# A change to a kernel

A Trainium2 kernel in raw Bass for eight cores. Each change is traced through the code before it is run; then its result is given, and at the end why.

## The inputs

From the reference program:

~~~python
D_MODEL = 2048
BATCH = 4
SEQ = 2048
DEPTH = 1
N_META = 16
S5_WIDTH = 1024
S5_GROUP = 16
S5_GROUPS = S5_WIDTH // S5_GROUP
S5_STATE = 64
N_DIR = 2
CONV_WIDTH = 1024
CONV_K = 3
FFN_HIDDEN = ((math.ceil(8 * D_MODEL / 3) + 255) // 256) * 256
IN_COLS = S5_WIDTH + 3 * CONV_WIDTH + 2 * D_MODEL
RMS_EPS = 1e-6
DT_MIN = 1e-3
DT_MAX = 1e-1
LAM_RE_MAX = -1e-4
kernel_name = 'hybrid_s5_shortconv_gated_encoder_block'
def setup_inputs(seed: int = 0) -> dict:
    key = jax.random.key(seed)
    ks = jax.random.split(key, 32)
    f32 = jnp.float32
    G, P, Q = S5_GROUPS, S5_STATE, S5_GROUP
    def nrm(k, shape, scale):
        return jax.random.normal(k, shape, f32) * scale
    x = nrm(ks[0], (BATCH, SEQ, D_MODEL), 1.0)
    meta = nrm(ks[1], (N_META, D_MODEL), 1.0)
    g_mix_pre = 1.0 + nrm(ks[2], (DEPTH, D_MODEL), 0.02)
    g_mix_post = 1.0 + nrm(ks[3], (DEPTH, D_MODEL), 0.02)
    g_ffn_pre = 1.0 + nrm(ks[4], (DEPTH, D_MODEL), 0.02)
    g_ffn_post = 1.0 + nrm(ks[5], (DEPTH, D_MODEL), 0.02)
    w_in = nrm(ks[6], (DEPTH, D_MODEL, IN_COLS), D_MODEL ** -0.5)
    gate_b = nrm(ks[7], (DEPTH, 2 * D_MODEL), 0.01)
    n_idx = jnp.arange(P, dtype=f32)
    lam_re = -0.5 + nrm(ks[8], (DEPTH, N_DIR, G, P), 0.01)
    lam_im = math.pi * n_idx + nrm(ks[9], (DEPTH, N_DIR, G, P), 0.01)
    log_dt = jax.random.uniform(ks[10], (DEPTH, N_DIR, G), f32,
                                math.log(DT_MIN), math.log(DT_MAX))
    b_re = nrm(ks[11], (DEPTH, N_DIR, G, P, Q), (2.0 * Q) ** -0.5)
    b_im = nrm(ks[12], (DEPTH, N_DIR, G, P, Q), (2.0 * Q) ** -0.5)
    c_re = nrm(ks[13], (DEPTH, N_DIR, G, Q, P), (2.0 * P) ** -0.5)
    c_im = nrm(ks[14], (DEPTH, N_DIR, G, Q, P), (2.0 * P) ** -0.5)
    d_skip = nrm(ks[15], (DEPTH, S5_WIDTH), 1.0)
    w_glu = nrm(ks[16], (DEPTH, S5_WIDTH, S5_WIDTH), S5_WIDTH ** -0.5)
    b_glu = nrm(ks[17], (DEPTH, S5_WIDTH), 0.01)
    w_s_up = nrm(ks[18], (DEPTH, S5_WIDTH, D_MODEL), S5_WIDTH ** -0.5)
    conv_w = nrm(ks[19], (DEPTH, CONV_K, CONV_WIDTH), CONV_K ** -0.5)
    conv_b = nrm(ks[20], (DEPTH, CONV_WIDTH), 0.01)
    w_c_up = nrm(ks[21], (DEPTH, CONV_WIDTH, D_MODEL), CONV_WIDTH ** -0.5)
    w_o = nrm(ks[22], (DEPTH, D_MODEL, D_MODEL), D_MODEL ** -0.5)
    w_ffn_in = nrm(ks[23], (DEPTH, D_MODEL, 2 * FFN_HIDDEN), D_MODEL ** -0.5)
    w_ffn_out = nrm(ks[24], (DEPTH, FFN_HIDDEN, D_MODEL), FFN_HIDDEN ** -0.5)
    return {'x': x, 'meta': meta, 'g_mix_pre': g_mix_pre, 'g_mix_post': g_mix_post,
            'g_ffn_pre': g_ffn_pre, 'g_ffn_post': g_ffn_post, 'w_in': w_in, 'gate_b': gate_b,
            'lam_re': lam_re, 'lam_im': lam_im, 'log_dt': log_dt, 'b_re': b_re, 'b_im': b_im,
            'c_re': c_re, 'c_im': c_im, 'd_skip': d_skip, 'w_glu': w_glu, 'b_glu': b_glu,
            'w_s_up': w_s_up, 'conv_w': conv_w, 'conv_b': conv_b, 'w_c_up': w_c_up,
            'w_o': w_o, 'w_ffn_in': w_ffn_in, 'w_ffn_out': w_ffn_out}
~~~

## The kernel

This version passes the check below. Parts that the changes do not touch are left out, as marked.

~~~python
import math
from contextlib import ExitStack
import numpy as np
import ml_dtypes
import concourse.bass as bass
import concourse.mybir as mybir
from concourse.ap import AP
from concourse.bass_utils import run_bass_kernel_spmd
F32 = mybir.dt.float32
BF16 = mybir.dt.bfloat16
I32 = mybir.dt.int32
ALU = mybir.AluOpType
AF = mybir.ActivationFunctionType
D = 2048
NTOK = 1024
NROW = 2080
NCH = 260
FFN = 5632
NFC = FFN // 128
TWO_PI = 2.0 * math.pi
SIN_S = 1.0 - 1e-5
NCORES = 8
LO = 16512
HI = 229376
NPOS = (130, 258)
EARLY = (1, 3, 5, 7, 9, 11)
TABLE_SET = {AF.Sqrt: "sqrt", AF.Exp: "exp", AF.Gelu_apprx_tanh: "gelu", AF.Sin: "silu", AF.Tanh: "silu", AF.Silu: "silu"}
def mk(v, dims, off=0):
    return AP(v.tensor, v.offset + off, [list(v.ap[0])] + [list(d) for d in dims])
class Op:
    def __init__(self, idx, eng, fns, cost, deps, prio, dma, slot, table, lag):
        self.idx, self.eng, self.fns, self.cost, self.deps = idx, eng, fns, cost, deps
        self.prio, self.dma, self.slot, self.table, self.lag = prio, dma, slot, table, lag
        self.is_output = False
class Sched:
    ENG = ("pe", "act", "dve", "pool", "sp")
    DMA_RATE = 330e3
    BASE = {"A": 0, "S": 100000, "M": 300000}
    BASE_D = {"pe": 200000, "act": 50000, "dve": 50000, "pool": 50000, "sp": 50000}
    def __init__(self, nc, stack):
        self.nc, self.stack = nc, stack
        self.eng = {"pe": nc.tensor, "act": nc.scalar, "dve": nc.vector, "pool": nc.gpsimd, "sp": nc.sync}
        self.ops = []
        self.last_w, self.readers, self.seen = {}, {}, set()
        self.inherit, self.touch, self.tiles = {}, {}, []
        self.stream = "A"
        self.sub = None
    def tile(self, name, shape, dtype, addr):
        nbytes = int(np.prod(shape[1:])) * (2 if dtype == BF16 else 4)
        lo, hi = addr, addr + nbytes
        assert LO + hi <= HI, ("SBUF overflow", name, hi)
        assert name not in self.touch, name
        self.inherit[name] = [n for (n, a, b) in self.tiles if a < hi and lo < b]
        self.touch[name] = set()
        self.tiles.append((name, lo, hi))
        return self.nc.alloc_sbuf_tensor_at(name, list(shape), dtype, offset=LO + addr)
    def add(self, eng, fns, cost, reads, writes, dma=None, slot=None, table=None, lag=0.0, early=0):
        idx = len(self.ops)
        deps = set()
        for k in list(reads) + list(writes):
            tn = k[0] if isinstance(k, tuple) else k
            if k not in self.seen:
# ... lines 63 to 81 left out
        for k in writes:
            self.last_w[k] = idx
            self.readers[k] = []
        base = self.BASE_D[eng] if self.stream == "D" else self.BASE[self.stream]
        prio = ((base + self.sub if self.sub is not None else base) - early, idx)
        self.ops.append(Op(idx, eng, fns, cost, deps, prio, dma, slot, table, lag))
        return self.ops[-1]
    def order(self):
        n = len(self.ops)
        users = [[] for _ in range(n)]
        left = [0] * n
        for o in self.ops:
            left[o.idx] = len(o.deps)
            for d in o.deps:
                users[d].append(o.idx)
# ... lines 97 to 106 left out
        self.start_at = at
        while len(out) < n:
            best = None
            for e in self.ENG:
                if not ready[e]:
                    continue
                t = max(free[e], min(at[i] for i in ready[e]))
                i = min((i for i in ready[e] if at[i] <= t + 1e-9), key=lambda i: self.ops[i].prio)
                if best is None or t < best[0]:
                    best = (t, i, e)
# ... lines 117 to 140 left out
    def emit(self):
        seq = self.order()
        sem = {e: self.stack.enter_context(self.nc.semaphore("s_" + e)) for e in self.ENG}
# ... lines 144 to 147 left out
        def wait(e, src, val):
            if src == e and e == "pe":
                return
            if src not in cnt:
                val = dcnt[src]
            if known[e].get(src, 0) >= val:
                return
            known[e][src] = val
            self.eng[e].wait_ge(sem[src] if src in cnt else dsem[src], val)
        for i in seq:
# ... lines 158 to 165 left out
            if o.dma is not None:
                if o.slot not in dsem:
                    dsem[o.slot] = self.stack.enter_context(self.nc.semaphore("d_" + o.slot))
# ... lines 169 to 178 left out
        for o in self.ops:
            if o.is_output:
                wait("sp", o.slot, 16)
        self.n_sems = len(dsem) + len(cnt)
    def dma(self, q, out, in_, nbytes, slot, reads=(), writes=(), is_output=False, lag=0.0):
        o = self.add(q, [lambda e: e.dma_start(out=out, in_=in_)], 1.0 if q == "pool" else 0.4, reads, writes, dma=nbytes, slot=slot, lag=lag)
        o.is_output = is_output
    def mms(self, items, reads, writes, lag=0.0):
        def one(o, l, r, st, sp):
            return lambda e: e.matmul(o, lhsT=l, rhs=r, start=st, stop=sp)
        fns = [one(*it[:5]) for it in items]
        self.add("pe", fns, sum(max(0.06, it[5] / 2400.0 + 0.0025) for it in items), reads, writes, lag=lag)
    def transposes(self, items, reads, writes, early=100000):
        def one(o, i, idn):
            return lambda e: e.transpose(out=o, in_=i, identity=idn)
        self.add("pe", [one(*it) for it in items], 0.08 * len(items), reads, writes, early=early)
    def act(self, out, in_, func, n, reads, writes, bias=0.0, scale=1.0, accum=None):
        ap = (not isinstance(bias, float)) + (not isinstance(scale, float))
        cost = 0.19 + 0.09 * ap + n / 1200.0 + (0.19 if accum is not None else 0.0)
        kw = {} if accum is None else {"accum_out": accum}
        if func == AF.Copy and isinstance(scale, float) and scale == 1.0:
            fn = lambda e: e.copy(out=out, in_=in_)
        elif isinstance(bias, float) and bias == 0.0:
            fn = lambda e: e.activation(out=out, in_=in_, func=func, scale=scale, **kw)
        else:
            fn = lambda e: e.activation(out=out, in_=in_, func=func, bias=bias, scale=scale, **kw)
        self.add("act", [fn], cost, reads, writes, table=TABLE_SET.get(func))
    def tt(self, out, a, b, op, n, reads, writes, f=1.0):
        self.add("dve", [lambda e: e.tensor_tensor(out=out, in0=a, in1=b, op=op)], (n * f + 151) / 960.0, reads, writes)
    def stt(self, out, in0, scalar, in1, op0, op1, n, reads, writes):
        self.add("dve", [lambda e: e.scalar_tensor_tensor(out=out, in0=in0, scalar=scalar, in1=in1, op0=op0, op1=op1)],
                 (n + 151) / 960.0, reads, writes)
    def ts(self, out, in0, s1, s2, op0, op1, n, reads, writes, f=0.5):
        if s2 is None:
            fn = lambda e: e.tensor_scalar(out=out, in0=in0, scalar1=s1, scalar2=None, op0=op0)
        else:
            fn = lambda e: e.tensor_scalar(out=out, in0=in0, scalar1=s1, scalar2=s2, op0=op0, op1=op1)
        self.add("dve", [fn], (n * f + 151) / 960.0, reads, writes)
    def scan(self, out, d0, d1, n, reads, writes):
        self.add("dve", [lambda e: e.tensor_tensor_scan(out=out, data0=d0, data1=d1, initial=0.0, op0=ALU.mult, op1=ALU.add)],
                 (2 * n + 151) / 960.0, reads, writes)
    def copy(self, out, in_, n, reads, writes, f=1.0):
        self.add("dve", [lambda e: e.tensor_copy(out=out, in_=in_)], (n * f + 151) / 960.0, reads, writes)
    def memset(self, out, val, reads, writes):
        self.add("dve", [lambda e: e.memset(out, val)], 0.07, reads, writes)
    def recip(self, out, in_, reads, writes):
        self.add("dve", [lambda e: e.reciprocal(out=out, in_=in_)], 0.17, reads, writes)
    def rsum(self, out, in_, reads, writes):
        self.add("dve", [lambda e: e.tensor_reduce(out=out, in_=in_, axis=mybir.AxisListType.X, op=ALU.add)], 0.17, reads, writes)
def build_nc():
    nc = bass.Bass("TRN2", target_bir_lowering=False)
    with ExitStack() as stack:
        S = Sched(nc, stack)
        _program(nc, S)
        S.emit()
    print("model", round(S.model_end, 1), "us,", S.n_sems, "semaphores")
    return nc
def _program(nc, S):
    def din(name, shape, dt=F32):
        return nc.dram_tensor(name, list(shape), dt, kind="ExternalInput").ap()
    def scratch(name, shape, dt):
        return nc.dram_tensor(name, list(shape), dt, kind="Internal").ap()
    xseq = din("xseq", [NROW, D])
    lam_d = din("lam", [128, 192])
    pB_d = din("pB", [8, 128, 512])
    vecs_d = din("vecs", [128, 136])
    cf_d = din("cf", [128, 1412])
    cb_d = din("cb", [128, 448], BF16)
    gains_d = din("gains", [4, 128, D])
    w_in = din("w_in", [64, 128, 16 * 128])
    w_glu = din("w_glu", [128, 8 * 1024])
    w_s_up = din("w_s_up", [16, 128, 8 * 128])
    w_c_up = din("w_c_up", [16, 128, 8 * 128])
    w_o = din("w_o", [4, 128, 16 * 512])
    w_fi = din("w_ffn_in", [88, 128, 16 * 128])
    w_fo = din("w_ffn_out", [16, 128, 11 * 512])
    out_d = nc.dram_tensor("out", [NTOK, D], F32, kind="ExternalOutput").ap()
    u_d = scratch("u_d", [2, 8, 128, 8 * 130], BF16)
    g_d = scratch("g_d", [8, 128, 8 * 128], BF16)
    yc_d = scratch("yc_d", [16, 128, NTOK], F32)
    gs_d = scratch("gs_d", [16, 128, NTOK], F32)
    hs_d = scratch("hs_d", [NTOK, D], F32)
    ps = [nc.alloc_psum_tensor("ps%d" % i, [128, 512], F32) for i in range(8)]
    pools = {"s": [0, 1, 2, 3], "d": [4, 5, 6, 7], "all": list(range(8))}
    rr = {"s": 0, "d": 0, "all": 0}
    def bank(p):
        i = pools[p][rr[p] % len(pools[p])]
        rr[p] += 1
        return ps[i], ("ps", i)
    def flat(ap):
        n = len(ap.ap) - 1
        names = "abcdef"[:n]
        return ap.rearrange("p " + " ".join(names) + " -> p (" + " ".join(names) + ")")
    cb = S.tile("cb", [128, 448], BF16, 0)
    kpos = S.tile("kpos", [128, 260], F32, 896)
    vecs = S.tile("vecs", [128, 136], F32, 1952)
    hb = S.tile("hb", [128, 40], F32, 2496)
    small = S.tile("small", [128, 64], F32, 2656)
    identb = cb[:, 0:128]
    I2b = cb[:, 128:192]
    masks = (cb[:, 192:320], cb[:, 320:448])
    V_GB, V_BGLU, V_CW, V_CB, V_DSK = 0, 32, 40, 64, 72
    hT = S.tile("hT", [128, 16, 1026], BF16, 3072)
    XIN = [S.tile("xin%d" % i, [128, D], F32, 35904 + 8192 * i) for i in range(3)]
    gpre = S.tile("gpre", [128, D], F32, 60480)
    XS = [S.tile("xs%d" % i, [128, D], BF16, 68672 + 4096 * i) for i in range(2)]
    wus = S.tile("wus", [128, 8, 16, 128], BF16, 76864)
    hTf = S.tile("hTf", [128, 16, 512], BF16, 109632)
    ubuf = S.tile("ubuf", [128, 8, 8, 130], BF16, 126016)
    uedge = S.tile("uedge", [128, 8, 32], BF16, 142656)
    hTe = S.tile("hTe", [128, 16, 32], BF16, 143168)
    tiles = [("own", t) for t in range(4)] + [("edge", 0)] + [("own", t) for t in range(4, 8)] + [("far", t) for t in range(8)]
    def load_x(i):
        kind, t = tiles[i]
        xb, key = XIN[i % 3], ("xin%d" % (i % 3),)
        slot = "xin%d" % (i % 3)
        if kind == "edge":
            S.dma("sp", xb[0:16, :], xseq[0:16, :], 131072, slot, writes=[key + (0,)])
            S.dma("sp", xb[16:32, :], xseq[NROW - 16:NROW, :], 131072, slot, writes=[key + (1,)])
        else:
            r0 = 16 + 128 * t + (1024 if kind == "far" else 0)
            S.dma("sp", xb[:], xseq[r0:r0 + 128, :], 1048576, slot, writes=[key + (0,), key + (1,)])
    expo = S.tile("expo", [128, 18 * 64], F32, 159808)
    lam = S.tile("lam_s", [128, 192], F32, 207552)
    for i in range(3):
        load_x(i)
        if i == 0:
            S.dma("sp", cb[:], cb_d, 114688, "cb", writes=["cb"])
            S.dma("sp", gpre[:], gains_d[0], 1048576, "gpre", writes=["gpre"])
            S.dma("sp", lam[:], lam_d, 98304, "lam", writes=["lam_s"])
            S.dma("sp", expo[:], cf_d[:, 0:1152], 589824, "expo", writes=["expo"])
            S.dma("sp", vecs[:], vecs_d, 69632, "vecs", writes=["vecs"])
            S.dma("sp", kpos[:], cf_d[:, 1152:1412], 133120, "kpos", writes=["kpos"])
    for m in range(8):
        S.dma("pool", flat(wus[:, m, :, :]), w_in[m], 1048576, "wus%d" % m, writes=[("wus", m)])
    def norm(i):
        kind, t = tiles[i]
        P = 32 if kind == "edge" else 128
        xb, xk = XIN[i % 3], [("xin%d" % (i % 3), 0), ("xin%d" % (i % 3), 1)]
        xs, sk = XS[i % 2], ("xs%d" % (i % 2),)
        sc, ck = small[0:P, i:i + 1], ("small", i)
        S.act(xs[0:P, :], xb[0:P, :], AF.Square, D, xk, [sk, ck], accum=sc)
        S.act(sc, sc, AF.Sqrt, 1, [ck], [ck], bias=1e-6, scale=1.0 / D)
        S.recip(sc, sc, [ck], [ck])
        S.stt(xs[0:P, :], xb[0:P, :], sc, gpre[0:P, :], ALU.mult, ALU.mult, D, xk + [ck, "gpre"], [sk])
    def trans(i):
        kind, t = tiles[i]
        xs, sk = XS[i % 2], ("xs%d" % (i % 2),)
        if kind == "edge":
            pb, pk = bank("d")
            pv = pb[:, 0:256].bitcast(BF16)
            S.transposes([(pv[:, k * 32:(k + 1) * 32], xs[0:32, k * 128:(k + 1) * 128], identb[0:32, 0:32]) for k in range(16)],
                         [sk, "cb"], [pk])
            S.copy(hTe[:], pv.rearrange("p (a b) -> p a b", a=16), 512, [pk], ["hTe"])
            S.copy(hT[:, :, 1024:1025], hTe[:, :, 15:16], 16, ["hTe"], [("hT", 8)])
            return
        for h in range(2):
            pb, pk = bank("d")
            pv = pb[:].bitcast(BF16)
            S.transposes([(pv[:, k * 128:(k + 1) * 128], xs[:, (8 * h + k) * 128:(8 * h + k + 1) * 128], identb) for k in range(8)],
                         [sk, "cb"], [pk])
            src = pv.rearrange("p (a b) -> p a b", a=8)
            if kind == "own":
                dst, dk = hT[:, 8 * h:8 * h + 8, 128 * t:128 * t + 128], ("hT", t)
            else:
                dst, dk = hTf[:, 8 * h:8 * h + 8, 128 * (t % 4):128 * (t % 4) + 128], ("hTf", t % 4)
            if h == 0:
                S.act(dst, src, AF.Copy, 1024, [pk], [dk + (h,)])
            else:
                S.copy(dst, src, 1024, [pk], [dk + (h,)], f=0.5)
        if kind == "far" and t == 0:
            S.copy(hT[:, :, 1025:1026], hTf[:, :, 0:1], 16, [("hTf", 0, 0), ("hTf", 0, 1)], [("hT", 9)])
    def uproj(src, keys, blk, far):
        off = 0 if far else 2
        for m in range(8):
            pb, pk = bank("d")
            S.mms([(pb[:, 0:512], wus[:, m, k, :], src[:, k, :], k == 0, k == 15, 512) for k in range(16)],
                  [("wus", m)] + keys, [pk])
            S.act(ubuf[:, m, 4 * blk:4 * blk + 4, off:off + 128], pb[:].rearrange("p (j n) -> p j n", j=4), AF.Copy, 512,
                  [pk], [("ubuf", m, blk)])
            if blk == 1:
                uout(m, far)
    def uout(m, far):
        S.dma("act", u_d[far, m], flat(ubuf[:, m, :, :]), 266240, "uo%d" % (m % 4), reads=[("ubuf", m, 0), ("ubuf", m, 1), ("ubuf", m, 2)],
              writes=[("u_d", m, far)])
    def uedge_copy(far):
        src = mk(uedge[:], [[32, 8], [1, 8], [8, 2]], off=16 * far)
        dst = mk(ubuf[:], [[1040, 8], [130, 8], [1, 2]], off=128 * far)
        S.copy(dst, src, 128, ["uedge"], [("ubuf", m, 2) for m in range(8)])
    norm(0)
    for i in range(len(tiles)):
        if i + 1 < len(tiles):
            norm(i + 1)
        if i + 3 < len(tiles):
            load_x(i + 3)
        trans(i)
        if i in (3, 8):
            blk = 0 if i == 3 else 1
            uproj(hT[:, :, 512 * blk:512 * blk + 512], [("hT", t, h) for t in range(4 * blk, 4 * blk + 4) for h in range(2)], blk, 0)
        if i == 4:
            pb, pk = bank("d")
            for m in range(8):
                S.mms([(pb[:, 32 * m:32 * m + 32], wus[:, m, k, :], hTe[:, k, :], k == 0, k == 15, 32) for k in range(16)],
                      [("wus", m), "hTe"], [pk])
            S.copy(flat(uedge[:]), pb[:, 0:256], 256, [pk], ["uedge"])
            uedge_copy(0)
        if i == 8:
            uedge_copy(1)
        if i in (12, 16):
            uproj(hTf[:, :, :], [("hTf", t, h) for t in range(4) for h in range(2)], (i - 12) // 4, 1)
    S.stream = "S"
    tbK = S.tile("tbK", [128, 2, 18 * 64], F32, 146496)
    wtab = S.tile("wtab", [128, 2, 8 * 64], F32, 155712)
    sm = S.tile("sm", [128, 16, 64], F32, 208320)
    TT = [S.tile("tt%d" % i, [128, 18 * 64], F32, 172672 + 4608 * i) for i in range(6)]
    qi = S.tile("qi", [128, 18 * 64], I32, 172672 + 4608 * 6)
    halfpi = small[:, 63:64]
    S.memset(halfpi, math.pi / 2, [], [("small", 63)])
    LRE, LIM, LDT = lam[:, 0:64], lam[:, 64:128], lam[:, 128:192]
    (s_lr, s_dt, s_ldt, s_th, s_zr, s_zi, s_den, s_t1, s_t2, s_t3, s_rho, s_phi) = range(12)
    def sv(i):
        return sm[:, i, :]
    def sk(i):
        return ("sm", i)
    NT = 18 * 64
    def range_reduce(r, x, q, n, keys):
        rk, xk, qk = keys
        S.ts(q, x, 1.0 / TWO_PI, None, ALU.mult, None, n, [xk], [qk])
        S.stt(r, q, -TWO_PI, x, ALU.mult, ALU.add, n, [qk, xk], [rk])
    S.ts(sv(s_lr), LRE, -1e-4, None, ALU.min, None, 64, ["lam_s"], [sk(s_lr)])
    S.act(sv(s_dt), LDT, AF.Exp, 64, ["lam_s"], [sk(s_dt)])
    S.tt(sv(s_ldt), sv(s_lr), sv(s_dt), ALU.mult, 64, [sk(s_lr), sk(s_dt)], [sk(s_ldt)])
    S.tt(sv(s_th), LIM, sv(s_dt), ALU.mult, 64, ["lam_s", sk(s_dt)], [sk(s_th)])
    v3 = lambda t: t.rearrange("p (m n) -> p m n", m=18)
    bc18 = lambda v: mk(v, [[0, 18], [1, 64]])
    ARG, EE, SS, CC, T1, T2 = [t[:] for t in TT]
    K_ = ["tt%d" % i for i in range(6)]
# ... lines 416 to 419 left out
    S.act(SS, T1, AF.Sin, NT, [K_[4]], [K_[2]], scale=SIN_S)
    S.act(T2, T1, AF.Abs, NT, [K_[4]], [K_[5]])
    S.act(CC, T2, AF.Sin, NT, [K_[5], ("small", 63)], [K_[3]], bias=halfpi, scale=-SIN_S)
    ARE, AIM = tbK[:, 0, :], tbK[:, 1, :]
# ... lines 424 to 429 left out
    S.tt(sv(s_den), sv(s_t1), sv(s_t2), ALU.add, 64, [sk(s_t1), sk(s_t2)], [sk(s_den)])
    S.recip(sv(s_den), sv(s_den), [sk(s_den)], [sk(s_den)])
    S.ts(sv(s_t3), are1, -1.0, None, ALU.add, None, 64, [kr], [sk(s_t3)])
    S.tt(sv(s_t1), sv(s_t3), sv(s_lr), ALU.mult, 64, [sk(s_t3), sk(s_lr)], [sk(s_t1)])
    S.tt(sv(s_t2), aim1, LIM, ALU.mult, 64, [ki, "lam_s"], [sk(s_t2)])
    S.tt(sv(s_zr), sv(s_t1), sv(s_t2), ALU.add, 64, [sk(s_t1), sk(s_t2)], [sk(s_zr)])
    S.tt(sv(s_zr), sv(s_zr), sv(s_den), ALU.mult, 64, [sk(s_zr), sk(s_den)], [sk(s_zr)])
    S.tt(sv(s_t1), aim1, sv(s_lr), ALU.mult, 64, [ki, sk(s_lr)], [sk(s_t1)])
    S.tt(sv(s_t2), sv(s_t3), LIM, ALU.mult, 64, [sk(s_t3), "lam_s"], [sk(s_t2)])
    S.tt(sv(s_zi), sv(s_t1), sv(s_t2), ALU.subtract, 64, [sk(s_t1), sk(s_t2)], [sk(s_zi)])
    S.tt(sv(s_zi), sv(s_zi), sv(s_den), ALU.mult, 64, [sk(s_zi), sk(s_den)], [sk(s_zi)])
    z8 = lambda i: mk(sv(i), [[0, 8], [1, 64]])
    m8 = lambda v: v.rearrange("p (m n) -> p m n", m=8)
    anr, ani = m8(ARE[:, 512:1024]), m8(AIM[:, 512:1024])
    t1v, t2v = m8(T1[:, 0:512]), m8(T2[:, 0:512])
    WR, WI = wtab[:, 0, :], wtab[:, 1, :]
    S.tt(t1v, anr, z8(s_zr), ALU.mult, 512, [kr, sk(s_zr)], [K_[4]])
    S.tt(t2v, ani, z8(s_zi), ALU.mult, 512, [ki, sk(s_zi)], [K_[5]])
    S.tt(m8(WR), t1v, t2v, ALU.subtract, 512, [K_[4], K_[5]], [("wtab", 0)])
    S.tt(t1v, anr, z8(s_zi), ALU.mult, 512, [kr, sk(s_zi)], [K_[4]])
    S.tt(t2v, ani, z8(s_zr), ALU.mult, 512, [ki, sk(s_zr)], [K_[5]])
    S.tt(m8(WI), t1v, t2v, ALU.add, 512, [K_[4], K_[5]], [("wtab", 1)])
    S.act(sv(s_rho), EE[:, 1024:1088], AF.Copy, 64, [K_[1]], [sk(s_rho)])
    S.ts(sv(s_t1), sv(s_th), 8.0, 2 * TWO_PI, ALU.mult, ALU.add, 64, [sk(s_th)], [sk(s_t1)])
    range_reduce(sv(s_phi), sv(s_t1), qi[:, 0:64], 64, (sk(s_phi), sk(s_t1), "qi"))
    S.ts(hb[:], vecs[:, 0:40], 0.5, None, ALU.mult, None, 40, ["vecs"], ["hb"])
    PT = S.tile("ptmp", [128, 2, 1024], F32, 159808)
    Wt = S.tile("Wt", [128, 2, 8, 128], BF16, 168000)
    M1 = [S.tile("M1_%d" % i, [128, 2, 8, 128], BF16, 172672 + 4096 * i) for i in range(2)]
    Mst = [S.tile("Mst%d" % i, [128, 2, 2, 4, 128], BF16, 180864 + 4096 * i) for i in range(2)]
    Vst = [S.tile("Vst%d" % i, [128, 2, 2, 4, 128], BF16, 189056 + 4096 * i) for i in range(2)]
    tA = S.tile("trA", [128, 1032], F32, 197248)
    tB = S.tile("trB", [128, 1032], I32, 201376)
    pB = S.tile("pB", [128, 4, 128], F32, 205504)
    def prep1(b):
        p = b % 2
        S.dma("sp", flat(pB[:]), pB_d[b], 262144, "pB", writes=["pB"])
        cc = lambda i: mk(pB[:, i, :], [[16, 8], [0, 8], [1, 16]])
        aa = lambda v: mk(v, [[1, 8], [64, 8], [0, 16]], off=8 * b)
        v4 = lambda v: v.rearrange("p (a b c) -> p a b c", a=8, b=8)
        ta, tb = PT[:, 0, :], PT[:, 1, :]
        ka, kb = ("ptmp", 0), ("ptmp", 1)
        w0, w1 = ("wtab", 0), ("wtab", 1)
        m1 = lambda i: flat(M1[p][:, i, :, :])
        ww = lambda i: flat(Wt[:, i, :, :])
        BR, BI, CR, CI = range(4)
        S.tt(v4(ta), cc(BR), aa(WR), ALU.mult, 1024, ["pB", w0], [ka])
        S.tt(v4(tb), cc(BI), aa(WI), ALU.mult, 1024, ["pB", w1], [kb])
        S.tt(ww(0), ta, tb, ALU.subtract, 1024, [ka, kb], [("Wt", 0)])
        S.tt(v4(ta), cc(BI), aa(WR), ALU.mult, 1024, ["pB", w0], [ka])
        S.tt(v4(tb), cc(BR), aa(WI), ALU.mult, 1024, ["pB", w1], [kb])
        S.tt(ww(1), ta, tb, ALU.add, 1024, [ka, kb], [("Wt", 1)])
        S.tt(v4(ta), cc(CR), aa(ARE), ALU.mult, 1024, ["pB", kr], [ka])
# ... lines 483 to 487 left out
    def prep2(b):
        p = b % 2
        WK = [("Wt", 0), ("Wt", 1)]
        MK = [("M1_%d" % p, 0), ("M1_%d" % p, 1)]
        for d in range(2):
            bs = [bank("s") for _ in range(2)]
            items = []
            for gq in range(4):
# ... lines 496 to 502 left out
            for hh in range(2):
                mkey = ("Mst%d" % p, d, hh)
                dst = Mst[p][:, d, hh, :, :]
                S.act(flat(dst), bs[hh][0][:], AF.Copy, 512, [bs[hh][1]], [mkey])
                S.tt(dst, dst, mk(masks[d], [[0, 4], [1, 128]]), ALU.mult, 512, [mkey, "cb"], [mkey], f=0.5)
            bs = [bank("s") for _ in range(2)]
            items = []
            for gq in range(4):
# ... lines 511 to 517 left out
            for hh in range(2):
                S.act(flat(Vst[p][:, d, hh, :, :]), bs[hh][0][:], AF.Copy, 512, [bs[hh][1]], [("Vst%d" % p, d, hh)])
    UB = [S.tile("Ub%d" % i, [128, 8, NCH], BF16, 57408 + 4160 * i) for i in range(2)]
    Xt = S.tile("Xt", [128, 2064], F32, 82112)
    Pt = S.tile("Pt", [128, 2064], F32, 82112 + 8256)
    Qt = S.tile("Qt", [128, 2064], F32, 82112 + 16512)
    CO = [S.tile("CO0", [128, 520], F32, 106880), S.tile("CO1", [128, 1032], F32, 108960)]
    SN = [S.tile("SN0", [128, 1040], F32, 113088), S.tile("SN1", [128, 2064], F32, 117248)]
    RH = [S.tile("RH0", [128, 520], F32, 125504), S.tile("RH1", [128, 1032], F32, 127584)]
    Gt = S.tile("Gt", [128, 2, 2, 4, 128], BF16, 131712)
    yt = S.tile("yt", [128, 8, 128], F32, 135808)
    GO = [S.tile("go%d" % i, [128, 8, 128], BF16, 139904 + 2048 * i) for i in range(2)]
    def load_u(b):
        ub = UB[b % 2]
        for far in range(2):
            for j in range(8):
                src = u_d[far, b].rearrange("(g c) (j n) -> j c g n", g=8, j=8)[j]
                S.dma("sp", ub[16 * j:16 * j + 16, :, 130 * far:130 * far + 130], src, 33280, "ub%d%d" % (far, b % 2), reads=[("u_d", b, far)],
                      writes=[("Ub%d" % (b % 2), j, far)])
    def ukeys(b):
        return [("Ub%d" % (b % 2), j, far) for j in range(8) for far in range(2)]
    def trig(b, d):
        NP = NPOS[d]
        W = 4 * NP
# ... lines 542 to 544 left out
        TK = [("trA", gq) for gq in range(4)]
# ... lines 546 to 555 left out
    def scan_stage(b, d):
        p = b % 2
        NP = NPOS[d]
        W = 4 * NP
        n0 = b * 8 + d * 4
        for gq in range(4):
            bs = [bank("s") for _ in range(2)]
            items = []
            for hh in range(2):
# ... lines 565 to 572 left out
        XK = [("Xt", ri, gq) for ri in range(2) for gq in range(4)]
        PK = [("Pt", 0), ("Pt", 1)]
        SK = [("SN%d" % d, 0), ("SN%d" % d, 1)]
        two = lambda t: t[:, 0:2 * W].rearrange("p (r w) -> p r w", r=2)
        swap = lambda t, w: mk(t[:], [[-w, 2], [1, w]], off=w)
        S.tt(two(Pt), two(Xt), mk(CO[d][:], [[0, 2], [1, W]]), ALU.mult, 2 * W, XK + ["CO%d" % d], PK)
        S.tt(Qt[:, 0:2 * W], Xt[:, 0:2 * W], SN[d][:], ALU.mult, 2 * W, XK + SK, ["Qt"])
# ... lines 580 to 585 left out
        ss = mk(SN[d][:], [[-W, 2], [NP, 4], [1, 128]], off=W + k0)
        o3 = lambda t: t[:, 0:1024].rearrange("p (r a k) -> p r a k", r=2, a=4)
        S.tt(o3(Xt), zs, cs, ALU.mult, 1024, PK + ["CO%d" % d], XK)
        S.tt(o3(Qt), zs, ss, ALU.mult, 1024, PK + SK, ["Qt"])
        S.tt(Gt[:, d, :, :, :].rearrange("p r a k -> p r (a k)"), Xt[:, 0:1024].rearrange("p (r k) -> p r k", r=2), swap(Qt, 512), ALU.add, 1024,
             XK + ["Qt"], [("Gt", d)])
    def out_stage(b):
        p = b % 2
        for g8 in range(8):
            S.act(yt[:, g8, :], UB[p][:, g8, 2:130], AF.Copy, 128, ukeys(b) + ["vecs"], [("yt", g8 // 4)],
                  scale=vecs[:, V_DSK + 8 * b + g8:V_DSK + 8 * b + g8 + 1])
        bs = [bank("s") for _ in range(2)]
        items = []
        for gq in range(4):
# ... lines 600 to 613 left out
        for hh in range(2):
            v = flat(yt[:, 4 * hh:4 * hh + 4, :])
            S.tt(v, v, bs[hh][0][:], ALU.add, 512, [("yt", hh), bs[hh][1]], [("yt", hh)])
        go, gk = GO[b % 2], "go%d" % (b % 2)
        S.act(flat(go[:]), flat(yt[:]), AF.Gelu_apprx_tanh, 1024, [("yt", 0), ("yt", 1)], [gk])
        S.dma("sp", g_d[b], flat(go[:]), 262144, gk, reads=[gk], writes=[("g_d", b)])
    S.sub = 0
    prep1(0)
    prep2(0)
    S.sub = 9
# ... lines 624 to 627 left out
        S.sub = 10 * (b + 1)
# ... lines 629 to 639 left out
    S.sub = None
    S.stream = "D"
    WR_ = [S.tile("wr%d" % i, [128, 16, 128], BF16, 35904 + 4096 * i) for i in range(3)]
    xcs = S.tile("xcs", [128, 1280], F32, 48192)
    vv = S.tile("vv", [128, NTOK], F32, 53312)
    cv = S.tile("cv", [128, 8, NTOK], BF16, 65728)
    ring = [0]
    def wload(src, k=16):
        i = ring[0] % 3
        ring[0] += 1
        S.dma("pool", flat(WR_[i][:, 0:k, :]), src, k * 65536, "wr%d" % i, writes=[("wr%d" % i,)])
        return WR_[i], ("wr%d" % i,)
    HT = [("hT", t, h) for t in range(8) for h in range(2)]
    HALO = [("hT", 8), ("hT", 9)]
    S3 = [(0, 342), (342, 684), (684, 1026)]
    def xmap(lo, hi):
        if hi <= 1024:
            return [(lo, hi, lo + 128)]
        return [(lo, 1024, lo + 128), (1024, 1025, 0), (1025, 1026, 1279)]
    for j in range(8):
        for s in (0, 2):
            wb, wk = wload(w_in[8 + 8 * s + j])
            for (lo, hi) in S3:
                pb, pk = bank("d")
                S.mms([(pb[:, 0:hi - lo], wb[:, k, :], hT[:, k, lo:hi], k == 0, k == 15, hi - lo) for k in range(16)],
                      [wk] + HT + HALO, [pk])
# ... lines 666 to 672 left out
        ZK = [("xcs", lo, a) for (lo, hi) in S3 for (a, z, c) in xmap(lo, hi)]
# ... lines 674 to 682 left out
        for blk in range(2):
            cs = slice(512 * blk, 512 * blk + 512)
            pb, pk = bank("d")
            S.mms([(pb[:, 0:512], wb[:, k, :], hT[:, k, cs], k == 0, k == 15, 512) for k in range(16)], [wk] + HT, [pk])
            S.tt(cv[:, j, cs], pb[:], vv[:, cs], ALU.mult, 512, [pk, "vv"], [("cv", j, blk)])
    CV = [[("cv", j, blk) for j in range(8)] for blk in range(2)]
    TC = [S.tile("tc%d" % i, [128, 512], F32, 48192 + 2048 * i) for i in range(2)]
    YS = [S.tile("ys%d" % i, [128, 512], F32, 52352 + 2048 * i) for i in range(2)]
    for m in range(16):
        wc, wck = wload(w_c_up[m], 8)
        wg, wgk = wload(w_in[48 + m])
        for blk in range(2):
            cs = slice(512 * blk, 512 * blk + 512)
            pc, pck = bank("d")
            S.mms([(pc[:], wc[:, k, :], cv[:, k, cs], k == 0, k == 7, 512) for k in range(8)], [wck] + CV[blk], [pck])
            pg, pgk = bank("d")
            S.mms([(pg[:], wg[:, k, :], hT[:, k, cs], k == 0, k == 15, 512) for k in range(16)], [wgk] + HT, [pgk])
            S.act(TC[blk][:], pg[:], AF.Tanh, 512, [pgk, "hb"], ["tc%d" % blk], bias=hb[:, 16 + m:17 + m], scale=0.5)
            S.stt(YS[blk][:], TC[blk][:], 1.0, pc[:], ALU.add, ALU.mult, 512, ["tc%d" % blk, pck], ["ys%d" % blk])
            S.dma("sp", yc_d[m][:, cs], YS[blk][:], 262144, "ys%d" % blk, reads=["ys%d" % blk], writes=[("yc_d", m, blk)], lag=4.0)
    for m in EARLY:
        wg, wgk = wload(w_in[32 + m])
        for blk in range(2):
            cs = slice(512 * blk, 512 * blk + 512)
            pg, pgk = bank("d")
            S.mms([(pg[:], wg[:, k, :], hT[:, k, cs], k == 0, k == 15, 512) for k in range(16)], [wgk] + HT, [pgk])
            S.act(YS[blk][:], pg[:], AF.Tanh, 512, [pgk, "hb"], ["ys%d" % blk], bias=hb[:, m:m + 1], scale=0.5)
            S.dma("sp", gs_d[m][:, cs], YS[blk][:], 262144, "ys%d" % blk, reads=["ys%d" % blk], writes=[("gs_d", m, blk)], lag=4.0)
    S.stream = "M"
    wgl = S.tile("wgl", [128, 8, 1024], BF16, 144000)
    for kq in range(2):
        S.dma("pool", flat(wgl[:, 4 * kq:4 * kq + 4, :]), w_glu[:, 4096 * kq:4096 * kq + 4096], 2097152, "wgl%d" % kq, writes=[("wgl", kq)])
    gT = S.tile("gT", [128, 8, 8, 128], BF16, 160384)
    for b in range(8):
# ... lines 717 to 719 left out
    GK = [("gT", b, g8) for b in range(8) for g8 in range(8)]
    g3 = S.tile("g3", [128, 8, NTOK], BF16, 179264)
    YR = [S.tile("yr%d" % i, [128, NTOK], F32, 195648 + 4096 * i) for i in range(4)]
    WM = [S.tile("wm%d" % i, [128, 24, 128], BF16, 35904 + 6144 * i) for i in range(3)]
    TS = [S.tile("tsm%d" % i, [128, 512], F32, 54336 + 2048 * i) for i in range(4)]
    mgd = S.tile("mgd", [128, 16, NTOK], BF16, 64576)
    GS = [S.tile("gs%d" % i, [128, NTOK], F32, 162880 + 4096 * i) for i in range(2)]
    gT2 = gT[:].rearrange("p b i n -> p b (i n)")
    for m in range(8):
        for blk in range(2):
            pb, pk = bank("all")
            S.mms([(pb[:], wgl[:, k, 128 * m:128 * m + 128], gT2[:, k, 512 * blk:512 * blk + 512], k == 0, k == 7, 512) for k in range(8)],
                  [("wgl", 0), ("wgl", 1)] + GK, [pk])
# ... lines 733 to 737 left out
    for m in range(16):
        wi = m % 3
        wb, wk = WM[wi], "wm%d" % wi
        S.dma("pool", flat(wb[:, 0:8, :]), w_s_up[m], 524288, wk + "s", writes=[(wk, 0)])
        yr, yk = YR[m % 4], ("yr%d" % (m % 4),)
        if m in EARLY:
# ... lines 744 to 746 left out
        else:
            S.dma("pool", flat(wb[:, 8:24, :]), w_in[32 + m], 1048576, wk + "g", writes=[(wk, 1)])
        S.dma("sp", yr[:], yc_d[m], 524288, "yr%d" % (m % 4), reads=[("yc_d", m, 0), ("yc_d", m, 1)], writes=[yk])
        for blk in range(2):
# ... lines 751 to 755 left out
            else:
                pg, pgk = bank("all")
                S.mms([(pg[:], wb[:, 8 + k, :], hT[:, k, cs], k == 0, k == 15, 512) for k in range(16)], [(wk, 1)] + HT, [pgk])
                S.act(t[:], pg[:], AF.Tanh, 512, [pgk, "hb"], [tk], bias=hb[:, m:m + 1], scale=0.5)
                src, sk_ = t[:], tk
            pc, pck = bank("all")
            S.mms([(pc[:], wb[:, k, :], g3[:, k, cs], k == 0, k == 7, 512) for k in range(8)], [(wk, 0)] + G3, [pck])
            S.stt(t[:], src, 1.0, pc[:], ALU.add, ALU.mult, 512, [sk_, pck], [tk])
            S.stt(mgd[:, m, cs], t[:], 0.5, yr[:, cs], ALU.mult, ALU.add, 512, [tk, yk], [("mgd", m, blk)])
    wo = S.tile("wo", [128, 4, 16, 512], BF16, 97344)
    for nb in range(4):
        for kq in range(4):
            S.dma("pool", flat(wo[:, nb, 4 * kq:4 * kq + 4, :]), w_o[nb][:, 2048 * kq:2048 * kq + 2048], 1048576, "wo%d" % nb,
                  reads=[("mgd", max(0, 4 * nb + kq - 2), 0)], writes=[("wo", nb, kq)])
    gpost = S.tile("gpost", [128, D], F32, 162880)
    gfpre = S.tile("gfpre", [128, D], F32, 171072)
    S.dma("sp", gpost[:], gains_d[1], 1048576, "gpost", writes=["gpost"])
    S.dma("sp", gfpre[:], gains_d[2], 1048576, "gfpre", writes=["gfpre"])
    OS = [S.tile("os%d" % i, [128, D], F32, 179264 + 8192 * i) for i in range(2)]
    xr = S.tile("xr", [128, D], F32, 195648)
    XG = [S.tile("xg%d" % i, [128, D], BF16, 203840 + 4096 * i) for i in range(2)]
    hN = S.tile("hN", [128, 16, NTOK], BF16, 3072)
    ssq = S.tile("ssq", [128, 48], F32, 212032)
    sg = S.tile("sg", [128, 32], F32, 212224)
    def rnorm(dst, dk, src, srck, bias):
        S.act(dst, src, AF.Sqrt, 1, srck, [dk], bias=bias, scale=1.0 / D)
        S.recip(dst, dst, [dk], [dk])
    for t in range(8):
# ... lines 784 to 786 left out
        for nb in range(4):
            pb, pk = bank("all")
            S.mms([(pb[:], mgd[:, k, 128 * t:128 * t + 128], wo[:, nb, k, :], k == 0, k == 15, 512) for k in range(16)],
                  [("wo", nb, kq) for kq in range(4)] + [("mgd", m, t // 4) for m in range(16)], [pk])
            S.act(xg[:, 0:512], pb[:], AF.Square, 512, [pk], [xk, ("ssq", t, nb)], accum=ssq[:, 4 * t + nb:4 * t + nb + 1])
            S.tt(os_[:, 512 * nb:512 * nb + 512], pb[:], gpost[:, 512 * nb:512 * nb + 512], ALU.mult, 512, [pk, "gpost"], [(ok, nb)])
        OK = [(ok, nb) for nb in range(4)]
# ... lines 794 to 802 left out
        for h in range(2):
            pb, pk = bank("all")
            pv = pb[:].bitcast(BF16)
            S.transposes([(pv[:, k * 128:(k + 1) * 128], xg[:, (8 * h + k) * 128:(8 * h + k + 1) * 128], identb) for k in range(8)],
# ... lines 807 to 813 left out
    WF = [S.tile("wf%d" % i, [128, 16, 128], BF16, 35904 + 4096 * i) for i in range(5)]
    SG = [S.tile("sgt%d" % i, [128, 512], F32, 56384 + 2048 * i) for i in range(4)]
    agr = S.tile("agr", [128, NFC, NTOK], BF16, 64576)
    fr = [0]
    def fload(src):
        i = fr[0] % 5
        fr[0] += 1
        S.dma("pool", flat(WF[i][:]), src, 1048576, "wf%d" % i, writes=[("wf%d" % i,)])
        return WF[i], ("wf%d" % i,)
    HN = [[("hN", t, h) for t in range(4 * blk, 4 * blk + 4) for h in range(2)] for blk in range(2)]
    for mi in range(NFC):
        wg, wgk = fload(w_fi[mi])
        wu, wuk = fload(w_fi[NFC + mi])
        for blk in range(2):
            cs = slice(512 * blk, 512 * blk + 512)
            pg, pgk = bank("all")
            S.mms([(pg[:], wg[:, k, :], hN[:, k, cs], k == 0, k == 15, 512) for k in range(16)], [wgk] + HN[blk], [pgk])
            pu, puk = bank("all")
            S.mms([(pu[:], wu[:, k, :], hN[:, k, cs], k == 0, k == 15, 512) for k in range(16)], [wuk] + HN[blk], [puk])
            ti = (2 * mi + blk) % 4
            S.act(SG[ti][:], pg[:], AF.Silu, 512, [pgk], ["sgt%d" % ti])
            S.tt(agr[:, mi, cs], pu[:], SG[ti][:], ALU.mult, 512, [puk, "sgt%d" % ti], [("agr", mi, blk)])
    WFO = [S.tile("wfo%d" % i, [128, 11, 512], BF16, 154688 + 11264 * i) for i in range(4)]
    gp2a = S.tile("gp2a", [128, 1536], F32, 199744)
    gp2b = S.tile("gp2b", [128, 512], F32, 205888)
    S.dma("sp", gp2a[:], gains_d[3][:, 0:1536], 786432, "gp2a", writes=["gp2a"])
    S.dma("sp", gp2b[:], gains_d[3][:, 1536:2048], 262144, "gp2b", writes=["gp2b"])
    facc = S.tile("facc", [128, 8, 1536], F32, 3072)
    HSA = [S.tile("hsa0", [128, 1536], F32, 52224), None]
    HSB = [S.tile("hsb0", [128, 512], F32, 58368), S.tile("hsb1", [128, 512], F32, 209280)]
    STG = [S.tile("stg%d" % i, [128, 512], F32, 60416 + 2048 * i) for i in range(2)]
    fs = S.tile("fs", [128, 48], F32, 208000)
    sqj = S.tile("sqj", [128, 512], BF16, 208256)
    def evac(t, nb, pb, pk):
        S.act(sqj[:], pb[:], AF.Square, 512, [pk], ["sqj", ("fs", t, nb)], accum=fs[:, 4 * t + nb:4 * t + nb + 1])
        if nb < 3:
            S.tt(facc[:, t, 512 * nb:512 * nb + 512], pb[:], gp2a[:, 512 * nb:512 * nb + 512], ALU.mult, 512, [pk, "gp2a"], [("facc", t, nb)])
        else:
            S.tt(STG[t % 2][:], pb[:], gp2b[:], ALU.mult, 512, [pk, "gp2b"], ["stg%d" % (t % 2)])
    def fomm(t, kc, pb, pk):
        S.mms([(pb[:], agr[:, 11 * kc + k, 128 * t:128 * t + 128], WFO[kc][:, k, :], kc == 0 and k == 0, kc == 3 and k == 10, 512)
               for k in range(11)], [("wfo%d" % kc,)] + [("agr", 11 * kc + k, t // 4) for k in range(11)], [pk])
    for nb in range(4):
        for kc in range(4):
            S.dma("pool", flat(WFO[kc][:]), w_fo[4 * kc + nb], 11 * 262144, "wfo%d" % kc,
                  reads=[("agr", 14 + 6 * kc, 0)] if nb == 0 else [], writes=[("wfo%d" % kc,)])
            if nb == 3:
# ... lines 861 to 867 left out
    HSA[1] = S.tile("hsa1", [128, 1536], F32, 199744)
    def load_h(t):
        i = t % 2
        S.dma("sp", HSA[i][:], hs_d[128 * t:128 * t + 128, 0:1536], 786432, "hsa%d" % i, reads=[("hs_d", t)], writes=["hsa%d" % i])
        S.dma("sp", HSB[i][:], hs_d[128 * t:128 * t + 128, 1536:2048], 262144, "hsb%d" % i, reads=[("hs_d", t)], writes=["hsb%d" % i])
    load_h(0)
    load_h(1)
    for t in range(8):
        i = t % 2
        pb, pk = ps[t], ("ps", t)
# ... lines 878 to 884 left out
        for c in range(3 if t == 7 else 1):
            lo, hi = (512 * c, 512 * c + 512) if t == 7 else (0, 1536)
            FK = [("facc", t, nb) for nb in range(lo // 512, hi // 512)]
# ... lines 888 to 909 left out
def _blocks(w, n):
    k, c = w.shape[0] // 128, w.shape[1] // n
    return np.ascontiguousarray(np.asarray(w).reshape(k, 128, c, n).transpose(2, 1, 0, 3)).reshape(c, 128, k * n)
def _core_inputs(inp, b, half, shared):
    x = np.asarray(inp["x"])[b]
    meta = np.asarray(inp["meta"])
    z16 = np.zeros((16, D), np.float32)
    perm = lambda r: r.reshape(128, 8, D).transpose(1, 0, 2).reshape(1024, D)
    if half == 0:
        xseq = np.concatenate([meta, perm(x[:1024]), perm(x[1024:]), z16], 0)
# ... lines 920 to 938 left out
    def fm(v):
        return np.asarray(v, np.float32).reshape(-1, 128).T
# ... lines 941 to 949 left out
    vecs[:, 72:136] = np.tile(np.asarray(inp["d_skip"][0]).reshape(64, 16).T, (8, 1))
# ... lines 951 to 953 left out
_NC_CACHE = {}
def kernel(**inputs):
# ... lines 956 to 968 left out
    nc = _NC_CACHE["nc"]
    res = run_bass_kernel_spmd(nc, in_maps, core_ids=list(range(NCORES)))
    out = np.zeros((4, 2048, D), np.float32)
    for c in range(NCORES):
# ... lines 973 to 979 left out
~~~

## The check

Each version is built for the chip and then run in the instruction-level simulator with its race detector on. The run must end, and the outputs must be finite and agree with the reference within bounds. A version can fail by a data race, a semaphore race, a deadlock, NaN or inf, wrong values, a read of memory that it has not written, or a refusal by the build. The simulator fills memory that was never written with NaN and refuses most reads of bytes that still belong to an earlier tile.

## Change 1, to the kernel above

~~~diff
--- before.py
+++ after.py
@@ -259,8 +259,8 @@
     gs_d = scratch("gs_d", [16, 128, NTOK], F32)
     hs_d = scratch("hs_d", [NTOK, D], F32)
     ps = [nc.alloc_psum_tensor("ps%d" % i, [128, 512], F32) for i in range(8)]
-    pools = {"s": [0, 1, 2, 3], "d": [4, 5, 6, 7], "all": list(range(8))}
-    rr = {"s": 0, "d": 0, "all": 0}
+    pools = {"s": [0, 1, 2, 3], "a": [4, 5], "t": [6, 7], "d": [4, 5, 6, 7], "all": list(range(8))}
+    rr = {"s": 0, "a": 0, "t": 0, "d": 0, "all": 0}
     def bank(p):
         i = pools[p][rr[p] % len(pools[p])]
         rr[p] += 1
@@ -282,6 +282,7 @@
     XIN = [S.tile("xin%d" % i, [128, D], F32, 35904 + 8192 * i) for i in range(3)]
     gpre = S.tile("gpre", [128, D], F32, 60480)
     XS = [S.tile("xs%d" % i, [128, D], BF16, 68672 + 4096 * i) for i in range(2)]
+    slot_of = lambda i: i % 2 if i < 9 else (2, 3, 0, 1)[(i - 9) % 4]
     wus = S.tile("wus", [128, 8, 16, 128], BF16, 76864)
     hTf = S.tile("hTf", [128, 16, 512], BF16, 109632)
     ubuf = S.tile("ubuf", [128, 8, 8, 130], BF16, 126016)
@@ -315,7 +316,7 @@
         kind, t = tiles[i]
         P = 32 if kind == "edge" else 128
         xb, xk = XIN[i % 3], [("xin%d" % (i % 3), 0), ("xin%d" % (i % 3), 1)]
-        xs, sk = XS[i % 2], ("xs%d" % (i % 2),)
+        xs, sk = XS[slot_of(i)], ("xs%d" % slot_of(i),)
         sc, ck = small[0:P, i:i + 1], ("small", i)
         S.act(xs[0:P, :], xb[0:P, :], AF.Square, D, xk, [sk, ck], accum=sc)
         S.act(sc, sc, AF.Sqrt, 1, [ck], [ck], bias=1e-6, scale=1.0 / D)
@@ -323,9 +324,9 @@
         S.stt(xs[0:P, :], xb[0:P, :], sc, gpre[0:P, :], ALU.mult, ALU.mult, D, xk + [ck, "gpre"], [sk])
     def trans(i):
         kind, t = tiles[i]
-        xs, sk = XS[i % 2], ("xs%d" % (i % 2),)
+        xs, sk = XS[slot_of(i)], ("xs%d" % slot_of(i),)
         if kind == "edge":
-            pb, pk = bank("d")
+            pb, pk = bank("t")
             pv = pb[:, 0:256].bitcast(BF16)
             S.transposes([(pv[:, k * 32:(k + 1) * 32], xs[0:32, k * 128:(k + 1) * 128], identb[0:32, 0:32]) for k in range(16)],
                          [sk, "cb"], [pk])
@@ -333,7 +334,7 @@
             S.copy(hT[:, :, 1024:1025], hTe[:, :, 15:16], 16, ["hTe"], [("hT", 8)])
             return
         for h in range(2):
-            pb, pk = bank("d")
+            pb, pk = bank("t")
             pv = pb[:].bitcast(BF16)
             S.transposes([(pv[:, k * 128:(k + 1) * 128], xs[:, (8 * h + k) * 128:(8 * h + k + 1) * 128], identb) for k in range(8)],
                          [sk, "cb"], [pk])
@@ -351,7 +352,7 @@
     def uproj(src, keys, blk, far):
         off = 0 if far else 2
         for m in range(8):
-            pb, pk = bank("d")
+            pb, pk = bank("a")
             S.mms([(pb[:, 0:512], wus[:, m, k, :], src[:, k, :], k == 0, k == 15, 512) for k in range(16)],
                   [("wus", m)] + keys, [pk])
             S.act(ubuf[:, m, 4 * blk:4 * blk + 4, off:off + 128], pb[:].rearrange("p (j n) -> p j n", j=4), AF.Copy, 512,
@@ -365,8 +366,7 @@
         src = mk(uedge[:], [[32, 8], [1, 8], [8, 2]], off=16 * far)
         dst = mk(ubuf[:], [[1040, 8], [130, 8], [1, 2]], off=128 * far)
         S.copy(dst, src, 128, ["uedge"], [("ubuf", m, 2) for m in range(8)])
-    norm(0)
-    for i in range(len(tiles)):
+    def stage_a(i):
         if i + 1 < len(tiles):
             norm(i + 1)
         if i + 3 < len(tiles):
@@ -376,7 +376,7 @@
             blk = 0 if i == 3 else 1
             uproj(hT[:, :, 512 * blk:512 * blk + 512], [("hT", t, h) for t in range(4 * blk, 4 * blk + 4) for h in range(2)], blk, 0)
         if i == 4:
-            pb, pk = bank("d")
+            pb, pk = bank("a")
             for m in range(8):
                 S.mms([(pb[:, 32 * m:32 * m + 32], wus[:, m, k, :], hTe[:, k, :], k == 0, k == 15, 32) for k in range(16)],
                       [("wus", m), "hTe"], [pk])
@@ -386,6 +386,9 @@
             uedge_copy(1)
         if i in (12, 16):
             uproj(hTf[:, :, :], [("hTf", t, h) for t in range(4) for h in range(2)], (i - 12) // 4, 1)
+    norm(0)
+    for i in range(5):
+        stage_a(i)
     S.stream = "S"
     tbK = S.tile("tbK", [128, 2, 18 * 64], F32, 146496)
     wtab = S.tile("wtab", [128, 2, 8 * 64], F32, 155712)
@@ -453,6 +456,11 @@
     S.ts(sv(s_t1), sv(s_th), 8.0, 2 * TWO_PI, ALU.mult, ALU.add, 64, [sk(s_th)], [sk(s_t1)])
     range_reduce(sv(s_phi), sv(s_t1), qi[:, 0:64], 64, (sk(s_phi), sk(s_t1), "qi"))
     S.ts(hb[:], vecs[:, 0:40], 0.5, None, ALU.mult, None, 40, ["vecs"], ["hb"])
+    S.stream = "A"
+    XS += [S.tile("xs%d" % (2 + i), [128, D], BF16, 197248 + 4096 * i) for i in range(2)]
+    for i in range(5, len(tiles)):
+        stage_a(i)
+    S.stream = "S"
     PT = S.tile("ptmp", [128, 2, 1024], F32, 159808)
     Wt = S.tile("Wt", [128, 2, 8, 128], BF16, 168000)
     M1 = [S.tile("M1_%d" % i, [128, 2, 8, 128], BF16, 172672 + 4096 * i) for i in range(2)]
~~~

### Trace

1. The hunks in order.
- `pools`/`rr`: new pools "a" = banks 4, 5 and "t" = banks 6, 7; "d" stays 4 to 7.
- `slot_of`: tiles 0 to 8 use slot `i % 2`; tiles 9 to 16 cycle through 2, 3, 0, 1.
- `norm`, `trans`: `XS` and its key come from `slot_of(i)`; the transposes use `bank("t")`.
- `uproj` and the edge matmuls use `bank("a")`.
- The loop body becomes `stage_a(i)`; `norm(0)` and trips 0 to 4 are traced before the "S" table section.
- After `S.ts(hb[:], ...)`: stream "A", new tiles `xs2`, `xs3` (bf16 [128, 2048]), trips 5 to 16, then stream "S".

2. Slots by hand. `slot_of` for i = 0..16 gives 0,1,0,1,0,1,0,1,0,2,3,0,1,2,3,0,1. `stage_a(i)` traces `norm(i + 1)` before `trans(i)`. Does `norm(i+1)` overwrite the slot that `trans(i)` reads?
- i=0: slots 1 and 0. i=4: 1 and 0. i=8: 2 and 0. i=10: 0 and 3. i=15: 1 and 0. i=16 has no norm.
- All neighbours in the list differ. `norm(11)` rewrites slot 0 in trip 10, after `trans(8)` of trip 8, under the same key `("xs0",)`.
- Slot 2 is first indexed by `norm(9)` in trip 8, after `XS +=`. Trips 0 to 4 reach only `norm(5)`, slot 1, so the list index is in range.
- `norm(9)` and `norm(10)` write all 128 partitions of `xs2`, `xs3` before `trans(9)`, `trans(10)` read them.

3. Bytes of the new tiles. `xs2` is 197248 to 201344 and `xs3` 201344 to 205440. `LO + 205440` = 221952 is below `HI` = 229376.
- Earlier tiles on these bytes: `TT[5]` at 172672 + 5·4608 = 195712 to 200320, and `qi` at 200320 to 204928.
- `tile` sets `self.inherit[name]` to all earlier overlapping tiles, so `xs2` inherits `tt5` and `qi`, and `xs3` inherits `qi`.
- The last printed use of `tt5` (T2) is `S.tt(m8(WI), t1v, t2v, ...)`, and of `qi` the `range_reduce(sv(s_phi), ...)`. Both are traced before `XS +=`, so every toucher exists when `norm(9)` first uses key `("xs2",)`.
- Later tiles: `trA` 197248 to 201376 overlaps `xs2` and 32 bytes of `xs3`; `trB` 201376 to 205504 overlaps `xs3`; `pB` starts at 205504, clear. `trA`, `trB` are declared after trip 16 and inherit the ones they overlap.
- The lines of `add` that consume `inherit` under `if k not in self.seen:` are left out, as are most of `order` and `emit`.

4. Name capture. Trips 5 to 16 now run after the "S" section has bound names in `_program`. Do `norm`, `trans`, `uproj`, `uout`, `uedge_copy`, `load_x` or `stage_a` read a rebound name?
- `def sk(i)` binds `sk` in `_program`, but `norm` and `trans` assign `xs, sk = ...` locally.
- `pb`, `pk`, `m`, `blk`, `off`, `src`, `dst` are locals of those functions.
- The free names include `S`, `slot_of`, `mk`, `tiles`, `XIN`, `XS`, `small`, `gpre`, `identb`, `hT`, `hTf`, `hTe`, `wus`, `ubuf`, `uedge`, `u_d`, `xseq`, `bank`, `flat`. No printed line between the two loops rebinds one, apart from `XS +=`, which appends the two new tiles.
- `S.sub` is still None until `S.sub = 0`, so the priority base is `BASE["A"]`.

5. Do the "S" tiles now declared in the middle overlap live phase-A tiles? `tbK` is 146496 to 155712, `wtab` to 159808, `sm` from 208320, `TT` from 172672. The phase-A tiles end with `hTe` at 143168 + 1024 = 144192. `halfpi` is column 63 of `small`, while `norm` uses columns 0 to 16. The ranges are disjoint. Tiles that reuse phase-A bytes (`UB`, `Xt`, `CO`, `WR_`) are still declared after trip 16.

6. Cycles. Dependencies in `add` are formed at `idx = len(self.ops)` from `last_w`, `readers` and `touch`, which hold only earlier ops, so the graph is acyclic. `norm(9)` now waits for the table section. That section reads `lam_s`, `expo`, `vecs` and `("small", 63)`, loaded in the first `load_x` trip or set by its own memset, and no phase-A compute result. `emit` walks one sequence, `seq = self.order()`. A DMA wait takes `val = dcnt[src]`, the count of DMAs emitted so far on that slot, so no wait names a later instruction.

7. Pool "t". `trans(0)` takes banks 6, 7, and so do tiles 1 to 3 (`rr` reaches 8). The edge tile takes bank 6. Tiles 5 to 16 then take 7 for h=0 and 6 for h=1.
- Each reuse writes key `("ps", 6)` or `("ps", 7)` after the reader `S.act(dst, src, AF.Copy, ...)` or `S.copy(dst, src, ...)` that lists `[pk]`.
- The Trainium skill, page "PSUM — Partial Sum Buffer", states that two engines on one bank and quadrant at once collide, reads against reads included. Here each fill has one reader: ScalarE for h=0, VectorE for h=1, on different banks.
- The reader engine of a bank swaps after the edge tile, with a PE write under the same key in between.
- The same page says a 2-byte transpose never accumulates, so stale bits play no part.

8. Pool "a". `uproj` at i=3 alternates 4, 5 over m = 0..7 (`rr` 8). The edge block takes bank 4. `uproj` at 8, 12 and 16 runs 5, 4, ... eight times each.
- Each group opens with `k == 0` as start and writes all 512 columns; m+2 waits on the `S.act` read of m through `pk`.
- The edge block puts eight groups in one bank at columns `32*m`. Could a later start clear an open group? All eight `mms` write `[pk]`, and each group's 16 matmuls are one op, closed before the next starts. A start clears bits, not data, so columns 0 to 255 are intact for `S.copy(flat(uedge[:]), ...)`.
- Pool "d" now begins at bank 4 with `rr` 0; its keys are the same `("ps", i)`, so the first "D" matmul follows the last phase-A reader.

9. Order within phase A. The trace order of trips is unchanged: `load_x(i + 3)` follows `norm(i)` of the previous trip on `XIN[i % 3]`, and `uedge_copy(1)` follows `uproj` and `uout(m, 0)` in trip 8. `load_u` reads `("u_d", b, far)` after all `uout` calls are traced. No semaphore slot is added and no block is removed. The Square into `xs2` is a bf16 SBUF write starting at partition 0, at an even address.

10. Weighing. No step found a fault. The riskiest new access is `norm(9)`'s `S.act(xs[0:P, :], ..., AF.Square, ...)` into `xs2` over `tt5` and `qi`, followed by `trA`/`trB` over `xs2`/`xs3`. The line `self.inherit[name] = [n for (n, a, b) in self.tiles if a < hi and lo < b]`, with the declaration placed after the last use of `qi`, closes it as far as the printed code shows. The arithmetic is unchanged, so the version should pass.

Verdict before the run: it passes the check (chance of passing: 85 in 100).

### Result

The version failed with a semaphore race.

~~~text
SemaphoreRace: Activation (I-1440) increments semaphore 129:d_uo1 from 16 to 32 and is not ordered after SP (I-1359)'s wait for it >= 16, which can be met by Activation (I-1329) (incremented it to 16) and also by this update: on hardware the wait may pass after either.
~~~

## Trying a fix

The message names Activation's increment of `d_uo1` from 16 to 32, at I-1440, and SP's wait for 16. `uout` uses `"uo%d" % (m % 4)`, so m = 1 and m = 5 share it. SP needs m = 1 for `load_u(1)`, whose `Ub1` bytes lie in `gpre`. With `slot_of`, `norm(16)`, the last reader of `gpre`, needs slot 1 from `trans(12)` only, likely ahead of `uproj` at trip 8. Formerly it needed slot 0 from `trans(14)`, which rewrites `hTf` after the `uproj` of trip 12. SP's wait now falls between m = 1 and m = 5, and nothing orders m = 5 after either. A repair needs a slot per m, for all pairs; delaying `load_u` would surrender the new overlap.

~~~diff
--- before.py
+++ after.py
@@ -361,5 +361,5 @@
                 uout(m, far)
     def uout(m, far):
-        S.dma("act", u_d[far, m], flat(ubuf[:, m, :, :]), 266240, "uo%d" % (m % 4), reads=[("ubuf", m, 0), ("ubuf", m, 1), ("ubuf", m, 2)],
+        S.dma("act", u_d[far, m], flat(ubuf[:, m, :, :]), 266240, "uo%d" % m, reads=[("ubuf", m, 0), ("ubuf", m, 1), ("ubuf", m, 2)],
               writes=[("u_d", m, far)])
     def uedge_copy(far):
~~~

Each slot then carries `uout(m, 0)` and `uout(m, 1)`. Before the second, Activation rewrites `("ubuf", m, 0)` at trip 12 and must wait for the first, so the increment to 32 follows the one that a wait for 16 counts. Four semaphores are added, well inside 256 by the printed slots. SBUF is unchanged. The remaining risk is a second race hidden by this one, since left-out scheduling lines decide the order; the visible dependencies show none. Chance of passing: 85 in 100.

The patched version passed the check.

The run confirms that one semaphore per m is enough in the check; the patched version was not run on a chip. It cures the fault: `uout(m, 1)` still shares with `uout(m, 0)`, but the trip 12 copy into `ubuf` waits for the first. No ordering edge is added and `slot_of` and the pool split stay; it gives up four semaphores. No other printed slot needs the same mend. The issue order, and that the two stores are those of m = 1 and m = 5, were inferred, since `order` is partly left out. The rewrite of `hTf` was not what held `norm(16)` back: `norm(16)` waited only for the transposes of `trans(14)`, and those took the banks of the old pool "d" that the trip 12 copies of m = 6 and m = 7 read. The transposes of `trans(13)`, for which `norm(15)` waited, followed the copies of m = 4 and m = 5 in the same way. A slot per m is also not the only repair: ordering the store of m + 4 after that of m would do as well.

## Why change 1 failed

The rule comes from the Trainium skill, page "DMA: Bandwidth & Descriptors": DMAs in flight on one semaphore can fill each other's count for a wait below their total, and the page advises one semaphore per in-flight slot. Each engine adds 1, so a mix can reach the awaited count, and a chip could read stale `u_d` (not run). Before the change, the trip 12 copies into `ubuf`, which wait for the far = 0 stores, stood ahead of `norm(16)`.

The trace in hindsight. Step 9 relied on "`load_u` reads `("u_d", b, far)` after all `uout` calls are traced". That took trace order for issue order, although `emit` walks `seq = self.order()`, which picks by readiness and priority. Its "no block is removed" missed that ordering edges vanished with the new banks and slots.

Step 6 quoted `val = dcnt[src]` and concluded "no wait names a later instruction". That excludes a deadlock only; it never asked whether a later store on the same slot can meet the wait.

No step visited `"uo%d" % (m % 4)`. Steps 2, 7 and 8 count slots and banks correctly but test only the new reuses. Listing what the last norms waited on before and after, with every tile that overlaps `gpre`, would have led to the stores. Step 10 ranked the `xs2` overlap as riskiest; the patched version keeps it unchanged.

To carry over. When a change splits a PSUM pool or adds buffer slots under a scheduler that reorders by readiness, list the orderings that the old reuse imposed, then check each DMA semaphore shared by several transfers: a waiter may now be issued between two increments, with the later one ordered neither after the wait nor after the increment that the wait counts.
